# A change to a kernel

A Trainium2 kernel in raw Bass. Each change is traced through the code before it is run; then its result is given, and at the end why.

## The inputs

From the reference program:

~~~python
D_MODEL = 1024
BATCH = 1
SEQ = 256
DEPTH = 1
HEAD_DIM = 64
D_MIX = D_MODEL
GDN_HEADS = (D_MIX // 2) // HEAD_DIM
GDN_WIDTH = GDN_HEADS * HEAD_DIM
SWA_Q_HEADS = (D_MIX - GDN_WIDTH) // HEAD_DIM
SWA_KV_HEADS = 2
SWA_GROUP = SWA_Q_HEADS // SWA_KV_HEADS
SWA_WIDTH = SWA_Q_HEADS * HEAD_DIM
SWA_KV_WIDTH = SWA_KV_HEADS * HEAD_DIM
WINDOW = 128
CONV_WIDTH = 4
CHUNK = 64
D_FF = ((8 * D_MODEL // 3 + 255) // 256) * 256
PROJ_WIDTH = 4 * GDN_WIDTH + 2 * GDN_HEADS + SWA_WIDTH + 2 * SWA_KV_WIDTH
EPS = 1e-6
DEPTH_2 = 2
N_MIXERS = 2
N_HEADS = 16
HEAD_DIM_2 = D_MODEL // N_HEADS
CONV_WIDTH_2 = 3
BRANCHES = ((128, 1), (512, 4), (2048, 16))
NUM_BUCKETS = 32
MAX_DISTANCE = 2048
D_FF_2 = ((8 * D_MODEL // 3 + 255) // 256) * 256
NEG_INF = -1e30
_drawn_inputs = setup_inputs
def setup_inputs(seed=0):
    out = dict(first_inputs(seed))
    for name, value in second_inputs(seed + 1).items():
        if name != "x":
            out[name + "_2"] = value
    return out
def setup_inputs(seed=0):
    import zlib
    import numpy as np
    out = dict(_drawn_inputs(seed))
    spreads = {}
    factors = {'q_norm_w': 3.393, 'k_norm_w': 3.835, 'rel_bias_2': 3.025, 'sinks': 6.881}
    for name, (base, spread) in spreads.items():
        noise = np.random.default_rng([zlib.crc32(name.encode()), seed]).standard_normal(out[name].shape)
        drawn = base * np.exp(spread * noise) if base else spread * noise
        out[name] = __import__('jax').numpy.asarray(drawn.astype(out[name].dtype))
    for name, factor in factors.items():
        out[name] = (out[name] * factor).astype(out[name].dtype)
    return out
~~~

## The kernel

This version passes the check below. Parts that the changes do not touch are left out, as marked.

~~~python
from contextlib import ExitStack
import numpy as np
import concourse.bass as bass
from concourse import mybir
F32, F32R = mybir.dt.float32, mybir.dt.float32r
ALU, ACT, AX = mybir.AluOpType, mybir.ActivationFunctionType, mybir.AxisListType
P = 128
T = 256
TT = T // P
HALF = P // 2
D = 1024
KD = D // P
# ... lines 13 to 18 left out
RING = 3
# ... lines 20 to 24 left out
EARLY_BLOCKS = 1
W_IN, W_OUT = 0, 11
FFN_BASE = [15, 64, 113]
CONV_BASE, CONV_OUT = 48, 60
QKV_BASE, ATT_OUT = 97, 109
N_WEIGHTS = 146
MOD_START = (0, 8, 16, 20, 24)
# ... lines 32 to 38 stand in the diff
STREAM_ORDER += list(zip([r for r in range(N_WEIGHTS + MOD_TOTAL) if r not in {q for q, _, _ in STREAM_ORDER}],
                         ["mod"] * MOD_TOTAL, range(MOD_TOTAL)))
STREAM_ORDER.sort()
GATES_LAST = {6: 8, 7: 9, 8: 10, 9: 6, 10: 7}
ROW_OF = {(kind, n): r for r, kind, n in STREAM_ORDER}
LOADS = [(kind, n, ROW_OF[kind, GATES_LAST.get(n, n) if kind == "w" else n])
         for _, kind, n in STREAM_ORDER if kind == "w" or n >= MOD_START[1]]
LOAD_AT = {(kind, n): i for i, (kind, n, _) in enumerate(LOADS)}
# ... lines 47 to 50 left out
def gate_block(f, j):
    return FFN_BASE[f] + max(3 * j - 1, 0)
def down_block(f, j):
    return FFN_BASE[f] + 3 * j + (4 if j < JF - 1 else 2)
def steps_of_pe():
    at, n = {}, 0
    for w in range(FFN_BASE[0]):
        n += 1
        at[w] = n
# ... lines 60 to 79 left out
    at = {w: w % 3 for w in range(FFN_BASE[0])}
# ... lines 81 to 90 left out
CONSTS = dict(ident=P, headsel=2, ones=1, flip=P, tri=P, future=P, levels=(NEXP + 1) * P, alibi=384)
# ... lines 92 to 94 left out
    out, at = {}, 0
# ... lines 96 to 100 left out
N_FIRST = C_AT["ones"][1]
V_AT, N_VEC = columns(VECS)
BIG_LIST = [(n, "dve") for n in ("kb01", "kb23", "q01", "q23")] + [("eg", "act")] \
# ... lines 104 to 109 stand in the diff
    def __init__(self, new):
        self.x_lower_loaded = new("x_lower_loaded")
        self.x_upper_loaded = new("x_upper_loaded")
# ... lines 113 to 176 left out
        self.head_squared = new("head_squared")
        self.head_sums = new("head_sums")
        self.head_inv = new("head_inv")
        self.head_rms = new("head_rms")
        self.coef_ready = new("coef_ready")
        self.big_ready = new("big_ready")
        self.big_read_dve = new("big_read_dve")
        self.big_read_act = new("big_read_act")
# ... lines 185 to 188 left out
        self.xt_ready = new("xt_ready")
        self.x_copied = new("x_copied")
# ... lines 191 to 195 left out
        self.xtr_ready = new("xtr_ready")
        self.xc_ready = new("xc_ready")
        self.below_ready = new("below_ready")
# ... lines 199 to 223 left out
        self.v_ready = new("v_ready")
        self.scores_ready = new("scores_ready")
# ... lines 226 to 232 stand in the diff
        self.pv_hi = new("pv_hi")
        self.pv_lo = new("pv_lo")
# ... lines 235 to 247 left out
def build(nc, stream, x_in, consts_in, vectors_in, gab_in, t5_onehot, t5_log, rel_bias, out):
    t5_scratch = nc.dram_tensor("t5_scratch", (16, 384), F32, kind="Internal")
    with ExitStack() as ctx:
# ... lines 251 to 282 left out
        h_hi, h_lo = normed(0)
# ... lines 284 to 289 left out
        ident, tri, future, headsel, ones = (const(n) for n in ("ident", "tri", "future", "headsel", "ones"))
        level_mask = [consts[:, C_AT["levels"][0] + P * i:C_AT["levels"][0] + P * (i + 1)] for i in range(NEXP + 1)]
        with ExitStack() as one:
# ... lines 293 to 299 left out
            AT, X, qkT, XT = (p1(n, [P, 4, 4 * P]) for n in ("AT", "X_inv", "qkT", "XT"))
# ... lines 301 to 314 left out
            ss = p1("swa_stat", [P, 3, TT * 10])
# ... lines 316 to 318 left out
        sc1 = nt[:, 0:6, :].rearrange("p a b -> p (a b)").rearrange("p (h c) -> p h c", h=4)
# ... lines 320 to 340 left out
        sc_other = inv_b[:, 320:1856].rearrange("p (h c) -> p h c", h=4)
# ... lines 342 to 366 left out
        A = [acc[:, 512 * i:512 * (i + 1)] for i in range(4)]
        B = [ctx.enter_context(nc.psum_tensor(f"bank{i}", [P, 512], F32)) for i in range(4, 8)]
        STAT = B[2]
        mod_bank = [STAT, B[3], B[2], B[3]]
        conv_banks = [[b[:, :] for b in B[0:3]], A[0:3]]
# ... lines 372 to 378 stand in the diff
            v = block.rearrange("p (c two) -> p c two", two=2)
            return v[:, :, 0], v[:, :, 1]
# ... lines 381 to 388 left out
        def blocks_of(buf, p):
            return buf[:, 2 * p:2 * p + 2, :].rearrange("p g (i c) -> p (g i) c", c=P)
# ... lines 391 to 397 stand in the diff
        shift2 = mods[:, 24:32]
        gate1, gate2 = mods[:, 16:24], mods[:, 40:48]
# ... lines 400 to 422 left out
        def _(sp):
            def load(i):
                if i >= RING:
                    kind, n, _ = LOADS[i - RING]
# ... lines 427 to 457 left out
        def _(pool):
# ... lines 459 to 462 left out
            pool.tensor_copy(second_ident[:, :].rearrange("p (o n) -> p n o", o=2),
                             second_by_offset(ident.unsqueeze(1), 1)[:, 0]).then_inc(s.pool_zeroed, 1)
# ... lines 465 to 468 left out
            pool.wait_ge(s.head_rms, 1)
# ... lines 470 to 475 left out
            for gi in range(4):
                pool.wait_ge(s.big_read_dve, big_reads(BIG_INDEX[f"kk{gi}"], "dve"))
# ... lines 478 to 506 left out
        def _(act):
            steps = [0]
            def link(ins):
                steps[0] += 1
                ins.then_inc(s.act_step, 1)
                act.wait_ge(s.act_step, steps[0])
# ... lines 513 to 518 left out
            def hi(w):
                r = weight_load(w)
                act.wait_ge(raw_landed[r % RING], (r // RING + 1) * 16)
                if FORMER[w] is not None:
                    act.wait_ge(s.block_used, STEP[FORMER[w]])
                act.activation(high_of(w), raw_of(r), ACT.Copy).then_inc(s.hi_ready, 1)
# ... lines 525 to 532 left out
            def root(n):
                act.wait_ge(s.inv_ready, n + 1)
                act.activation(rms[:, :], inv[:, :], ACT.Sqrt).then_inc(s.rms_ready, 1)
                if n in (2, 4):
                    act.wait_ge(s.rstd_ready, ROWED.index(n) + 1)
                    act.activation(rrow[:, :], B[3][:, 256:512], ACT.Copy).then_inc(s.row_copied, 1)
            def h_high(n, ks=range(KD)):
                for k in ks:
# ... lines 541 to 543 left out
                    else:
                        act.activation(normed(n)[0][:, k, :], nt[:, k, :], ACT.Copy).then_inc(s.h_hi_ready, 1)
# ... lines 546 to 552 left out
            def mod_rows_copy(half, u):
                act.wait_ge(s.ada_used, 4 * half + 2 * u + 2)
                act.activation(mod_rows[half][u], B[u][:, :], ACT.Copy).then_inc(s.rows_copied, 1)
# ... lines 556 to 558 left out
            for q in range(4):
                act.activation(high_of(0)[:, 2 * q:2 * q + 2, :], raw_of(r)[:, 2 * q:2 * q + 2, :], ACT.Copy).then_inc(s.first_hi, 1)
# ... lines 561 to 566 left out
            act.activation(gab_wh[:, :], gab_w[:, :], ACT.Copy).then_inc(s.gab_hi, 1)
# ... lines 568 to 571 left out
            def feature(w):
                act.wait_ge(s.conv_done, w + 1)
                act.activation(dest[w], cacc.rearrange("p (a b) -> p a b", a=2), ACT.Silu).then_inc(s.feature_ready, 1)
                if w < 4:
                    act.wait_ge(s.feature_ready, w + 1)
                    act.activation(head_sq[w].rearrange("p (a b) -> p a b", a=2), dest[w], ACT.Square).then_inc(s.head_squared, 1)
            for w in range(6):
# ... lines 579 to 584 left out
                act.activation(pad[:, :, 3:259], A[w % 4].rearrange("p (a b) -> p a b", a=2), ACT.Copy).then_inc(s.pad_ready, 1)
                if w:
                    feature(w - 1)
                if w == 0:
                    act.wait_ge(s.gab_product, 1)
                    act.activation(gabT, B[0][0:16, 0:T], ACT.Copy).then_inc(s.gab_copied, 1)
# ... lines 591 to 598 left out
            def window_queries(w):
                act.wait_ge(s.block_used, w + 1)
                act.activation(qs[:, 2 * (w - 6):2 * (w - 6) + 2, :], two(A[w % 4]), ACT.Copy).then_inc(s.proj_evac, 1)
                act.activation(head_sq[w - 2], A[w % 4], ACT.Square).then_inc(s.head_squared, 1)
            def gates(w):
                act.wait_ge(s.block_used, w + 1)
                act.activation(zT[:, 2 * (w - 9):2 * (w - 9) + 2, :], two(A[w % 4]), ACT.Copy).then_inc(s.proj_evac, 1)
            hi(8)
            feature(5)
            window_queries(6)
            act.wait_ge(s.head_inv, 1)
            act.activation(hs[:, 2, :], hs[:, 1, :], ACT.Sqrt).then_inc(s.head_rms, 1)
            hi(9)
# ... lines 612 to 614 left out
            hi(10)
            act.wait_ge(s.block_used, 9)
            act.activation(ks[:, :], A[0][:, 0:256], ACT.Copy).then_inc(s.proj_evac, 1)
            act.activation(swa_vT, A[0][:, 256:512], ACT.Copy).then_inc(s.proj_evac, 1)
            act.activation(head_sq[6][:, 0:256], A[0][:, 0:256], ACT.Square).then_inc(s.head_squared, 1)
            act.wait_ge(s.big_ready, BIG_INDEX["eg"] + 1)
            act.activation(eg.rearrange("p a b -> p (a b)"), big("eg")[:, :], ACT.Exp).then_inc(s.big_read_act, 1)
# ... lines 622 to 635 stand in the diff
                for hh in hhs:
                    for part, (c0, c1) in enumerate(((0, 256), (256, 384))):
                        act.activation(sc[:, hh, c0:c1], sc[:, hh, c0:c1], ACT.Exp,
                                       bias=st[:, 1, 2 * hh + part:2 * hh + part + 1],
# ... lines 640 to 645 stand in the diff
                for hh in range(4):
                    act.wait_ge(s.ptrans_ready, 4 * a + hh + 1)
                    act.activation(pT[:, hh, :], bank[hh][:, 0:384], ACT.Copy).then_inc(s.ptrans_copied, 1)
            def pv_high(a, bank, dst):
                act.wait_ge(s.pv_ready, a + 1)
                act.activation(dst, bank.rearrange("p (a b) -> p a b", a=2), ACT.Copy).then_inc(s.pv_hi, 1)
            def compact_copy(l, p):
                act.wait_ge(s.xc_ready, 2 * (l - 1) + p + 1)
                act.activation(XC[:, p, :], B[2 + p][:, :], ACT.Copy).then_inc(s.xc_copied, 1)
            def below_copy(l, p):
                act.wait_ge(s.p_ready, 2 * (l - 1) + p + 1)
                act.activation(Pm[:, p, :], B[p][:, 0:256], ACT.Copy).then_inc(s.p_copied, 1)
            def corner_copy(p):
                act.wait_ge(s.p_ready, 2 * (NEXP - 1) + p + 1)
                act.activation(Pm6[p], B[p][HALF:P, :], ACT.Copy).then_inc(s.corner_copied, 1)
            def full_copy(n, gi, bank):
                act.wait_ge(s.xf_ready, n)
                act.activation(X[:, gi, :], bank[:, :], ACT.Copy).then_inc(s.xf_copied, 1)
            for gi in range(4):
                act.wait_ge(s.xtr_ready, gi + 1)
                act.activation(X[:, gi, :].rearrange("p (i lo hi) -> p i lo hi", lo=4, hi=32),
                               big(f"tr{gi}")[:, :].rearrange("p (i hi lo) -> p i lo hi", lo=4, hi=32), ACT.Copy).then_inc(s.x_copied, 1)
            for l in range(1, NEXP):
# ... lines 669 to 679 stand in the diff
            corner_copy(1)
# ... lines 681 to 686 stand in the diff
            act.activation(u0, B[0][:, :], ACT.Copy).then_inc(s.u_copied, 1)
            act.wait_ge(s.proj_evac, 6)
            act.activation(zT[:, :, :], zT[:, :, :], ACT.Silu).then_inc(s.gates_ready, 1)
            act.wait_ge(s.o0_ready, 1)
            for par in range(2):
                rows = slice(64 * par, 64 * par + 64)
                act.activation(oT[rows, :, 0:P], B[2 + par][rows, :].rearrange("p (a b) -> p a b", a=4), ACT.Copy).then_inc(s.o_copied, 1)
            act.wait_ge(s.vn_ready, 1)
            act.activation(vn, B[0][:, :], ACT.Copy).then_inc(s.vn_copied, 1)
            act.wait_ge(s.o1_ready, 1)
            for par in range(2):
                rows = slice(64 * par, 64 * par + 64)
                act.activation(oT[rows, :, P:T], B[par][rows, :].rearrange("p (a b) -> p a b", a=4), ACT.Copy).then_inc(s.o_copied, 1)
# ... lines 700 to 702 left out
            act.activation(os_[:, 2, :], os_[:, 1, :], ACT.Sqrt).then_inc(s.o_rms, 1)
            for i in range(2):
                act.wait_ge(s.o_gated, i + 1)
                act.activation(h_hi[:, 2 * i:2 * i + 2, :], oT[:, 2 * i:2 * i + 2, :], ACT.Copy).then_inc(s.o_hi_done, 1)
# ... lines 707 to 709 left out
            def silu(f, j, t):
# ... lines 711 to 713 left out
                act.activation(sg[:, T * t:T * t + T], B[t][:, 0:256], ACT.Silu,
                               scale=rms[:, t:t + 1] if f else 1.0).then_inc(s.silu_ready, 1)
            def hid_high(f, j):
                act.wait_ge(s.ht_ready, JF * f + j + 1)
                act.activation(hid_parts(j)[0].rearrange("p a b -> p (a b)"), B[2][:, :], ACT.Copy).then_inc(s.hid_hi_ready, 1)
            def spread(f, half):
                act.wait_ge(s.bc_ready, f + half + 1)
                act.activation(along[:, 512 * half:512 * half + 512], B[3][:, :], ACT.Copy).then_inc(s.bc_copied, 1)
# ... lines 722 to 727 left out
            def turn(n):
                link(act.activation(root_tmp[:, :], ones, ACT.Sqrt))
                for k in range(KD):
                    act.wait_ge(s.x_turned, 4 * (n - 2) + k // 2 + 1)
                    act.activation(normed(n)[0][:, k, :], turned(n, k), ACT.Identity, scale=norm_scale[n][:, k:k + 1]).then_inc(s.h_hi_ready, 1)
# ... lines 733 to 737 left out
            def ffn(f, following):
# ... lines 739 to 744 left out
                for j in range(JF):
# ... lines 746 to 748 left out
                    if f + j == 0:
                        act.wait_ge(s.h_lo_ready, 8 * 2)
                        for i, (c, t) in enumerate(BY_FEATURES):
                            act.wait_ge(s.xt_psum, i + 1)
                            act.activation(xt[:, t, 512 * c:512 * c + 512], A[2 * c + t], ACT.Copy).then_inc(s.xt_copied, 1)
# ... lines 754 to 771 left out
            for i in range(4):
# ... lines 773 to 779 left out
                act.activation(o_hi[:, 2 * i:2 * i + 2, :], yb, ACT.Copy).then_inc(s.by_hi, 1)
# ... lines 781 to 785 left out
            for i in range(5):
# ... lines 787 to 793 left out
                if i < 4:
# ... lines 795 to 797 left out
                    for t in range(TT):
                        act.activation(v2[:, i % 2, t, :], A[2][:, 256 * t:256 * t + 256], ACT.Copy, scale=rms[:, t:t + 1]).then_inc(s.v_scaled, 1)
# ... lines 800 to 807 left out
            for i, (c, t) in enumerate(BY_TOKENS):
                square_piece(6, i, c, t)
                if c:
                    act.wait_ge(s.fin_inv, t + 1)
                    act.activation(rms[:, t:t + 1], inv[:, t:t + 1], ACT.Sqrt).then_inc(s.fin_rms, 1)
            for i, (c, t) in enumerate(BY_TOKENS[0:3]):
                act.wait_ge(s.y_turned, i + 1)
                act.activation(stage[:, 4 * c:4 * c + 4, P * t:P * t + P], Bs[(2, 3, 0)[i]].rearrange("p (k c) -> p k c", k=4),
                               ACT.Copy).then_inc(s.staged_act, 1)
        @block.vector
        def _(dve):
            steps = [0]
            def link(ins):
                steps[0] += 1
                ins.then_inc(s.dve_step, 1)
                dve.wait_ge(s.dve_step, steps[0])
            def lo(w):
                dve.wait_ge(s.hi_ready, w)
                dve.tensor_tensor(low_of(w), raw_of(weight_load(w)), high_of(w), ALU.subtract).then_inc(s.lo_ready, 1)
            def accumulate(m):
                r = mod_load(m)
                part = max(i for i in range(4) if MOD_START[i] <= m)
                k = m - MOD_START[part]
                mod_acc = mod_accs[part]
                dve.wait_ge(raw_landed[r % RING], 16 * (r // RING + 1))
                if k:
                    dve.wait_ge(s.mod_accumulated, m - MOD_START[1])
                if part < 2:
                    new = mod_acc_first if k < FIRST_BLOCKS else mod_acc
                    old = mod_acc_first if k <= FIRST_BLOCKS else mod_acc
                    if k == 0:
                        dve.tensor_scalar(new, raw[:, r % RING, :], c_act[:, 0:1], None, ALU.mult).then_inc(s.mod_accumulated, 1)
                    else:
                        dve.scalar_tensor_tensor(out=new, in0=raw[:, r % RING, :], scalar=c_act[:, k:k + 1],
                                                 in1=old, op0=ALU.mult, op1=ALU.add).then_inc(s.mod_accumulated, 1)
                    return
                lower, upper = raw[:, r % RING, 0:BLOCK // 2], raw[:, r % RING, BLOCK // 2:]
                if k == 0:
                    link(dve.tensor_scalar(mod_acc, lower, c_act[:, 0:1], None, ALU.mult))
                else:
                    link(dve.scalar_tensor_tensor(out=mod_acc, in0=lower, scalar=c_act[:, 2 * k:2 * k + 1],
                                                  in1=mod_acc, op0=ALU.mult, op1=ALU.add))
                dve.scalar_tensor_tensor(out=mod_acc, in0=upper, scalar=c_act[:, 2 * k + 1:2 * k + 2],
                                         in1=mod_acc, op0=ALU.mult, op1=ALU.add).then_inc(s.mod_accumulated, 1)
            def modulation(part):
                dve.wait_ge(s.mod_summed, part)
# ... lines 854 to 862 left out
            def inverse_mean(n):
                dve.wait_ge(s.sumsq_ready, n + 1)
                link(dve.tensor_scalar(ms[:, :], B[3][:, 0:TT], 1.0 / D, EPS, ALU.mult, ALU.add))
                dve.reciprocal(inv[:, :], ms[:, :]).then_inc(s.inv_ready, 1)
# ... lines 867 to 869 left out
            def first_low(k):
                dve.wait_ge(s.h_hi_ready, k + 1)
                dve.tensor_tensor(h_lo[:, k, :], nt[:, k, :], h_hi[:, k, :], ALU.subtract).then_inc(s.h_lo_ready, 1)
# ... lines 873 to 915 left out
            def first_lows(quarters):
                r = weight_load(0)
                for q in quarters:
                    part = slice(2 * q, 2 * q + 2)
# ... lines 920 to 994 left out
            def big_read(name, ins):
                assert ("dve" == BIG_LIST[BIG_INDEX[name]][1])
                ins.then_inc(s.big_read_dve, 1)
            def wait_big(name):
                dve.wait_ge(s.big_ready, BIG_INDEX[name] + 1)
            def wait_read(name):
                dve.wait_ge(s.big_read_dve, big_reads(BIG_INDEX[name], "dve"))
# ... lines 1002 to 1009 left out
            dve.reciprocal(hs[:, 1, :], hs[:, 0, :]).then_inc(s.head_inv, 1)
            lo(9)
            hsv = hs[:, 2, :].rearrange("p (t c) -> p t c", t=TT)
            dve.wait_ge(s.head_rms, 1)
# ... lines 1014 to 1029 left out
            dve.wait_ge(s.big_read_act, big_reads(BIG_INDEX["eg"], "act"))
# ... lines 1031 to 1041 left out
            def decay(gi):
# ... lines 1043 to 1045 left out
                big_read(f"G{gi}", dve.tensor_tensor(four(DT[:, gi, :]), four(big(f"G{gi}")[:, :]),
# ... lines 1047 to 1053 left out
            for gi in range(4):
                wait_big(f"kk{gi}")
                dve.wait_ge(s.d_normed, gi + 1)
                big_read(f"kk{gi}", dve.tensor_tensor(AT[:, gi, :], big(f"kk{gi}")[:, :], DT[:, gi, :], ALU.mult))
            dve.wait_ge(s.head_sums, 2)
            link(dve.tensor_scalar(ss[:, 0, :], STAT[:, 96:116], 1.0 / HD, EPS, ALU.mult, ALU.add))
            dve.reciprocal(ss[:, 1, :], ss[:, 0, :]).then_inc(s.head_inv, 1)
# ... lines 1061 to 1070 stand in the diff
                                                    op0=ALU.mult, op1=ALU.mult))
            for i, name in enumerate(("sq01", "sq23")):
                wait_big(name)
                big_read(name, dve.scalar_tensor_tensor(out=qs[:, 2 * i:2 * i + 2, :], in0=qs[:, 2 * i:2 * i + 2, :],
                                                        scalar=qk_w[:, :], in1=two(big(name)), op0=ALU.mult, op1=ALU.mult))
            for gi in range(4):
# ... lines 1077 to 1082 stand in the diff
                    dve.wait_ge(s.scores_ready, 4 * a + hh + 1)
                    if a < 2:
                        head = 2 * a + hh // 2 + 4 * (hh % 2)
                        ins = dve.scalar_tensor_tensor(out=sc[:, hh, :], in0=const("alibi"), scalar=2.0 ** -(head + 1),
                                                       in1=bank[hh][:, 0:384], op0=ALU.mult, op1=ALU.add)
                    else:
                        ins = dve.tensor_tensor(sc[:, hh, :], t5[:, 4 * (a - 2) + hh, :], bank[hh][:, 0:384], ALU.add)
                    ins.then_inc(s.scores_biased, 1)
                    dve.wait_ge(s.scores_biased, 4 * a + hh + 1)
                    for part, (c0, c1) in enumerate(((0, 256), (256, 384))):
                        link(dve.tensor_reduce(st[:, 0, 2 * hh + part:2 * hh + part + 1], sc[:, hh, c0:c1], AX.X, ALU.max))
                c = slice(2 * hhs[0], 2 * hhs[-1] + 2)
                if a < 2:
                    sk = sink2[:, 4 * a + hhs[0]:4 * a + hhs[-1] + 1, :].rearrange("p h t -> p (h t)")
# ... lines 1097 to 1119 stand in the diff
                    dve.wait_ge(s.qt_ready, 2 * (l - 1) + p + 1)
                    for par, q in enumerate((B[p][:, 256:512], B[2 + p][:, 0:256])):
                        old, new = blocks_of_parity(now, p, par), blocks_of_parity(then, p, par)
                        if now is then:
                            dve.tensor_tensor(new[:, :, 0:HALF], old[:, :, 0:HALF], q.rearrange("p (q c) -> p q c", q=4),
                                              ALU.subtract).then_inc(s.x_updated, 1)
                        else:
# ... lines 1127 to 1142 stand in the diff
                    pv_low(0, A[0], h_lo[:, 4:6, :], h_hi[:, 4:6, :])
            for p in range(2):
                dve.wait_ge(s.qt_ready, 2 * (NEXP - 1) + p + 1)
                corner = X[0:HALF, 2 * p:2 * p + 2, :].rearrange("p g (i c) -> p (g i) c", c=P)[:, :, HALF:P]
                dve.tensor_tensor(corner, corner, B[2 + p][0:HALF, :].rearrange("p (q c) -> p q c", c=HALF),
                                  ALU.subtract).then_inc(s.xt_ready, 1)
            pv_low(1, A[0], h_lo[:, 6:8, :], h_hi[:, 6:8, :])
            lo(W_OUT + 2)
# ... lines 1151 to 1157 left out
            for _ in range(OUTPUT_BLOCKS):
                accumulate(at)
# ... lines 1160 to 1162 left out
            dve.reciprocal(os_[:, 1, :], os_[:, 0, :]).then_inc(s.o_inv, 1)
# ... lines 1164 to 1198 left out
            def turn(n, last):
# ... lines 1200 to 1214 left out
                dve.reciprocal(inv[:, :], ms[:, :]).then_inc(s.inv_ready, 1)
# ... lines 1216 to 1296 left out
            for i in range(5):
                w, a = QKV_BASE + 3 * i, i + 1
                if i:
                    softmax_max(a, Bs, sc2)
                if i < 4:
                    if i == 0:
                        lo(w + 2)
                        lo(w + 3)
                        dve.wait_ge(s.row_copied, 2)
                        link(dve.tensor_scalar(back(rrow2[:, :], TT), rrow[:, :].rearrange("p (n c) -> p n c", n=TT), HD ** -0.5, None, ALU.mult))
                    lo(w + 4)
                    dve.wait_ge(s.block_used, STEP[w])
                    for mt in range(2):
                        dve.tensor_tensor(q2[:, i % 2, mt, :].rearrange("p (n c) -> p n c", n=TT), back(A[0][:, T * mt:T * mt + T], TT),
# ... lines 1311 to 1316 stand in the diff
                    dve.tensor_tensor(k2[:, i % 2, :, :], two(A[1]), both(rrow[:, :]), ALU.mult).then_inc(s.qk_scaled, 1)
                    lo(w + 6)
                if i:
                    pv_low(a, A[3] if i < 4 else Bs[0], o_lo[:, 2 * i - 2:2 * i, :], o_hi[:, 2 * i - 2:2 * i, :])
            lo(FFN_BASE[2])
            lo(FFN_BASE[2] + 1)
            turn(5, ATT_OUT + 3)
            ffn(2, None)
            def final_stats(t):
# ... lines 1326 to 1328 left out
                dve.reciprocal(inv[:, t:t + 1], ms[:, t:t + 1]).then_inc(s.fin_inv, 1)
# ... lines 1330 to 1346 left out
        def _(pe):
# ... lines 1348 to 1489 left out
            def modulation(part, columns=range(16)):
                pe.wait_ge(s.mod_accumulated, MOD_START[part + 1] - MOD_START[1])
# ... lines 1492 to 1507 left out
            def project(w, halfway=None):
                wait_bank(w)
                if w < 2:
                    column_half(w, A[w], range(4, KD))
                else:
                    column_block(w, A[w % 4], halfway=halfway)
            for w in range(6):
                project(w)
                if w == 0:
                    pe.wait_ge(s.gab_lo, 1)
                    for k in range(KD):
                        a, b = gab_wh[:, 16 * k:16 * k + 16], gab_wl[:, 16 * k:16 * k + 16]
                        ins = three(B[0][0:16, 0:T], a, b, h_hi[:, k, :], h_lo[:, k, :], k == 0, k == KD - 1)
# ... lines 1521 to 1523 left out
                if w == 1:
                    pe.wait_ge(s.gab_copied, 1)
                    for t in range(TT):
                        ins = pe.transpose(STAT[:, 16 * t:16 * t + 16], gabT[:, P * t:P * t + P], ident[0:16, 0:16])
                    ins.then_inc(s.gab_ready, 1)
                if w == 4:
                    pe.wait_ge(s.masks_loaded, 16)
                    pe.wait_ge(s.gate_done, 1)
                    for t in range(TT):
# ... lines 1533 to 1542 stand in the diff
                before(name)
                for i, tile in enumerate(tiles):
                    for n, t in enumerate(tts):
                        for par in range(2):
                            col = coef(2 * tile + par, t)
                            ins = mm(big(name)[64 * par:64 * par + 64, width * i + P * n:width * i + P * n + P],
                                     col.broadcast_to([P, HD]), rhs, True, True)
                filled(name, ins)
            def by_token(name, src, t):
                before(name)
                for i in range(4):
                    ins = pe.transpose(big(name)[:, P * i:P * i + P], src[:, i, P * t:P * t + P], ident)
                filled(name, ins)
            def decay(gi):
                before(f"G{gi}")
                for i in range(4):
                    col = 8 * (gi // 2) + 2 * i + gi % 2
                    ins = mm(big(f"G{gi}")[:, P * i:P * i + P], g[:, col:col + 1].broadcast_to([P, P]), tri, True, True)
# ... lines 1561 to 1571 left out
            def kq_sums(w):
                pe.wait_ge(s.head_squared, w + 1)
                return head_sums(lambda i, t: head_sq[w][:, 256 * i + P * t:256 * i + P * t + P], 2, 64 + 4 * w, 16)
            def window_sums(w):
                pe.wait_ge(s.head_squared, w + 1)
# ... lines 1577 to 1602 left out
            project(9, lambda: decay(3))
# ... lines 1604 to 1607 left out
            for t in range(TT):
                ins = pe.transpose(A[3][:, P * t:P * t + P], swa_vT[:, P * t:P * t + P], ident)
# ... lines 1610 to 1621 stand in the diff
                        if a == 1:
                            pe.wait_ge(s.scores_biased, hh + 1)
                        elif a > 0:
                            pe.wait_ge(s.ptrans_copied, 4 * a - 4 + hh + 1)
                    for own in (True, False):
                        for hh in (2 * b, 2 * b + 1):
                            r = slice(64 * (hh % 2), 64 * (hh % 2) + 64)
                            if own:
                                mm(bank[hh][:, 0:256], q(b)[r, P:T], k(b)[r, 0:T], True, True)
                            else:
# ... lines 1632 to 1638 stand in the diff
                        pe.wait_ge(s.pv_lo, 1)
                    for i in range(3):
                        ins = pe.transpose(bank[hh][:, P * i:P * i + P], sc[:, hh, P * i:P * i + P], perm)
                    ins.then_inc(s.ptrans_ready, 1)
            def values(a, bank, pT, v, out=None):
# ... lines 1644 to 1648 left out
                for hh in range(4):
                    pe.wait_ge(s.ptrans_copied, 4 * a + hh + 1)
                    o = out[64 * (hh % 2):64 * (hh % 2) + 64, 256 * (hh // 2):256 * (hh // 2) + 256]
                    mm(o[:, 0:P], v(0, hh), pT[:, hh, 256:384], True, True)
                    mm(o[:, P:T], v(0, hh), pT[:, hh, 0:P], True, False)
                    ins = mm(o[:, P:T], v(1, hh), pT[:, hh, P:2 * P], False, True)
                ins.then_inc(s.pv_ready, 1)
            swa_q = lambda a: (lambda i: qs[:, 2 * a + i, :])
            swa_k = lambda i: ks[:, :]
            swa_v = lambda t, hh: vs[:, t, 64 * (hh % 2):64 * (hh % 2) + 64]
            pe.wait_ge(s.big_read_dve, big_reads(BIG_INDEX["sq23"], "dve"))
# ... lines 1660 to 1674 stand in the diff
                    ins = mm(B[2 + p][HALF * par:HALF * par + HALF, :].rearrange("p (q c) -> p q c", c=P),
                             second_ident[:, :], src, True, True)
                ins.then_inc(s.xc_ready, 1)
            def compact(l, p):
# ... lines 1679 to 1681 left out
                for q in range(4):
                    for par in range(2):
                        i = 2 * (q % 2) + par
                        ins = mm(B[2 + p][HALF * par:HALF * par + HALF, P * q:P * q + P],
                                 halves(X_of[l][:, 2 * p + q // 2, P * i:P * i + P], l)[1], ident, True, True)
# ... lines 1687 to 1726 left out
            for l in range(1, NEXP):
                for p in range(2):
                    if l > 1:
                        compact(l, p)
                    elif p:
                        pe.wait_ge(s.x_copied, 4)
                        chosen_rows(1)
# ... lines 1734 to 1745 stand in the diff
            turn_full(0, B[2])
            last_below(1)
# ... lines 1748 to 1752 left out
            transposes(1, A, sc_other, ident)
# ... lines 1754 to 1756 left out
            pe.wait_ge(s.xt_ready, 4 + 1)
# ... lines 1758 to 1771 left out
            pe.wait_ge(s.xt_ready, 4 + 2)
# ... lines 1773 to 1972 left out
def lay_out(v):
# ... lines 1974 to 2004 left out
    for _, kind, n in STREAM_ORDER:
# ... lines 2006 to 2008 left out
        part = max(i for i in range(4) if MOD_START[i] <= n)
        k, at = n - MOD_START[part], MOD_COLS[part]
# ... lines 2011 to 2051 left out
~~~

## The check

Each version is built for the chip and then run in the instruction-level simulator with its race detector on. The run must end, and the outputs must be finite and agree with the reference within bounds. A version can fail by a data race, a semaphore race, a deadlock, NaN or inf, wrong values, a read of memory that it has not written, or a refusal by the build. The simulator fills memory that was never written with NaN and refuses most reads of bytes that still belong to an earlier tile.

## Change 1, to the kernel above

~~~diff
--- before.py
+++ after.py
@@ -32,7 +32,7 @@
 MOD_COLS = (0, 2048, 4096, 5120)
 MOD_TOTAL = MOD_START[-1]
 LOOP_W = 14
-MOD_AT = ((0, 8), (9, 1), (10, 1), (W_OUT, 1 + EARLY_BLOCKS), (W_OUT + 2, 2), (LOOP_W, 7 - EARLY_BLOCKS)) + tuple((FFN_BASE[0] + 3 * j + 2, 1) for j in (2, 3, 4, 5))
+MOD_AT = ((0, 8), (9, 1), (10, 1), (W_OUT, 1 + EARLY_BLOCKS), (W_OUT + 2, 1), (LOOP_W, 8 - EARLY_BLOCKS)) + tuple((FFN_BASE[0] + 3 * j + 2, 1) for j in (2, 3, 4, 5))
 def raw_index(w):
     return w + sum(n for at, n in MOD_AT if at <= w)
 STREAM_ORDER = [(raw_index(w), "w", w) for w in range(N_WEIGHTS)]
@@ -104,6 +104,7 @@
     + [(n, "dve") for n in ["v0", "v1", "kt"] + [f"{u}{gi}" for u in ("G", "kk", "qk") for gi in range(4)]
        + ["sk", "sq01", "sq23"]] + [(f"tr{gi}", "act") for gi in range(4)]
 BIG_INDEX = {n: i for i, (n, _) in enumerate(BIG_LIST)}
+BIG_BANKS = [0, 1, 2] * 2 + [0, 1] + [3, 2, 0, 1] * 3 + [3, 2, 0] + [1, 0, 2, 1]
 def big_reads(upto, engine):
     return sum(e == engine for _, e in BIG_LIST[:upto + 1])
 class Semaphores:
@@ -226,7 +227,9 @@
         self.scores_biased = new("scores_biased")
         self.negmax_ready = new("negmax_ready")
         self.exp_ready = new("exp_ready")
+        self.sums_inverted = new("sums_inverted")
         self.probs_ready = new("probs_ready")
+        self.probs_first_ready = new("probs_first_ready")
         self.ptrans_ready = new("ptrans_ready")
         self.ptrans_copied = new("ptrans_copied")
         self.pv_ready = new("pv_ready")
@@ -372,7 +375,7 @@
         Bs = [b[:, :] for b in B]
         acc_of = [None, A, Bs, A, A, A]
         turn_banks = {2: Bs[2:4] + A[0:2], 3: A, 4: Bs[2:4] + Bs[0:2], 5: Bs[2:4] + A[0:2]}
-        BIGB = [B[0], B[1], B[3]]
+        BIGB = [B[0], B[1], B[3], A[0]]
         def halves(block, l):
             if l % 2:
                 return block[:, 0:HALF], block[:, HALF:P]
@@ -391,7 +394,7 @@
         def blocks_of_parity(buf, p, par):
             return buf[:, 2 * p:2 * p + 2, :].rearrange("p g (i two c) -> p (g i) two c", two=2, c=P)[:, :, par, :]
         def big(name):
-            return BIGB[BIG_INDEX[name] % 3]
+            return BIGB[BIG_BANKS[BIG_INDEX[name]]]
         def soft_of(a):
             return soft_other if a == 1 else soft
         norm_scale = [a1[:, :], a2[:, :], vecs("mix0"), vecs("ffn0"), vecs("mix1"), vecs("ffn1"), vecs("final")]
@@ -622,14 +625,13 @@
             for gi in range(4):
                 act.wait_ge(s.d_shifted, gi + 1)
                 act.activation(DT[:, gi, :], DT[:, gi, :], ACT.Exp).then_inc(s.d_ready, 1)
+            act.wait_ge(s.head_inv, 2)
+            act.activation(ss[:, 2, :], ss[:, 1, :], ACT.Sqrt).then_inc(s.head_rms, 1)
             gates(9)
             hi(11)
-            act.wait_ge(s.head_inv, 2)
-            act.activation(ss[:, 2, :], ss[:, 1, :], ACT.Sqrt).then_inc(s.head_rms, 1)
             act.wait_ge(s.v_transposed, 1)
             act.activation(vs[:, :, :].rearrange("p t c -> p (t c)"), A[3][:, 0:T], ACT.Copy).then_inc(s.v_ready, 1)
             gates(10)
-            hi(12)
             def exps(a, sc, hhs=range(4)):
                 st = soft_of(a)
                 act.wait_ge(s.negmax_ready, 2 * a + hhs[0] // 2 + 1 if a < 2 else a + 3)
@@ -640,6 +642,12 @@
                                        accum_out=st[:, 2, 2 * hh + part:2 * hh + part + 1]).then_inc(s.exp_ready, 1)
                 if a < 2 and hhs[-1] == 3:
                     act.activation(st[:, 3, :], st[:, 3, :], ACT.Exp).then_inc(s.exp_ready, 1)
+            def divide_first_block(a, sc):
+                act.wait_ge(s.sums_inverted, a + 1)
+                st = soft_of(a)
+                for hh in range(4):
+                    act.activation(sc[:, hh, 256:384], sc[:, hh, 256:384], ACT.Copy,
+                                   scale=st[:, 5, 2 * hh + 1:2 * hh + 2]).then_inc(s.probs_first_ready, 1)
             def probs_copy(a, bank, pT):
                 if a == 0:
                     act.wait_ge(s.row_scaled, 2)
@@ -669,11 +677,19 @@
                 for p in range(2):
                     compact_copy(l, p)
                     below_copy(l, p)
-                if l < 5:
-                    exps((l - 1) // 2, (sc1, sc_other)[(l - 1) // 2], range(2 * ((l - 1) % 2), 2 * ((l - 1) % 2) + 2))
+                if l == 1:
+                    exps(0, sc1, range(2))
+                if l == 2:
+                    exps(0, sc1, range(2, 4))
+                if l == 3:
+                    exps(1, sc_other, range(2))
+                    hi(12)
+                if l == 4:
+                    divide_first_block(0, sc1)
+                    exps(1, sc_other, range(2, 4))
                 if l == 5:
                     probs_copy(0, A, pT1)
-                    hi(13)
+                    divide_first_block(1, sc_other)
                     pv_high(0, A[0], h_hi[:, 4:6, :])
             corner_copy(0)
             full_copy(1, 0, B[2])
@@ -681,6 +697,7 @@
             full_copy(2, 2, B[3])
             full_copy(3, 1, B[0])
             full_copy(4, 3, B[1])
+            hi(13)
             probs_copy(1, A, pT1)
             pv_high(1, A[0], h_hi[:, 6:8, :])
             act.wait_ge(s.u_ready, 1)
@@ -1061,10 +1078,6 @@
             for gi in range(4):
                 wait_big(f"qk{gi}")
                 big_read(f"qk{gi}", dve.tensor_tensor(qkT[:, gi, :], big(f"qk{gi}")[:, :], DT[:, gi, :], ALU.mult))
-            for _ in range(EARLY_BLOCKS):
-                accumulate(at)
-                at += 1
-            lo(W_OUT)
             wait_big("sk")
             dve.wait_ge(s.proj_evac, 3)
             big_read("sk", dve.scalar_tensor_tensor(out=ks[:, :], in0=ks[:, :], scalar=vecs("kn_w"), in1=big("sk")[:, 0:256],
@@ -1077,6 +1090,10 @@
                 dve.wait_ge(s.x_masked, gi + 1)
                 dve.tensor_tensor(four(XT[:, gi, :]), ident.unsqueeze(1).broadcast_to([P, 4, P]), four(XT[:, gi, :]),
                                   ALU.subtract).then_inc(s.xt_ready, 1)
+            for _ in range(EARLY_BLOCKS):
+                accumulate(at)
+                at += 1
+            lo(W_OUT)
             def softmax_max(a, bank, sc, hhs=range(4)):
                 st = soft_of(a)
                 for hh in hhs:
@@ -1097,23 +1114,26 @@
                     link(dve.tensor_tensor(st[:, 0, c], st[:, 0, c], sk, ALU.max))
                     link(dve.tensor_tensor(st[:, 3, c], sk, st[:, 0, c], ALU.subtract))
                 dve.tensor_scalar(st[:, 1, c], st[:, 0, c], -1.0, None, ALU.mult).then_inc(s.negmax_ready, 1)
-            def softmax_div(a, sc):
+            def softmax_inverse(a):
                 st = soft_of(a)
                 dve.wait_ge(s.exp_ready, 8 * (a + 1) + min(a + 1, 2))
                 if a < 2:
                     link(dve.tensor_tensor(st[:, 4, :], st[:, 2, :], st[:, 3, :], ALU.add))
-                    link(dve.reciprocal(st[:, 5, :], st[:, 4, :]))
+                    dve.reciprocal(st[:, 5, :], st[:, 4, :]).then_inc(s.sums_inverted, 1)
                 else:
-                    link(dve.reciprocal(st[:, 5, :], st[:, 2, :]))
+                    dve.reciprocal(st[:, 5, :], st[:, 2, :]).then_inc(s.sums_inverted, 1)
+            def softmax_div(a, sc):
+                st = soft_of(a)
+                dve.wait_ge(s.sums_inverted, a + 1)
                 for hh in range(4):
-                    for part, (c0, c1) in enumerate(((0, 256), (256, 384))):
-                        dve.tensor_scalar(sc[:, hh, c0:c1], sc[:, hh, c0:c1], st[:, 5, 2 * hh + part:2 * hh + part + 1],
-                                          None, ALU.mult).then_inc(s.probs_ready, 1)
+                    ins = dve.tensor_scalar(sc[:, hh, 0:256], sc[:, hh, 0:256], st[:, 5, 2 * hh:2 * hh + 1], None, ALU.mult)
+                    if a >= 2:
+                        ins = dve.tensor_scalar(sc[:, hh, 256:384], sc[:, hh, 256:384], st[:, 5, 2 * hh + 1:2 * hh + 2], None, ALU.mult)
+                    ins.then_inc(s.probs_ready, 1)
             def pv_low(a, bank, dst, high):
                 dve.wait_ge(s.pv_hi, a + 1)
                 dve.tensor_tensor(dst, bank.rearrange("p (a b) -> p a b", a=2), high, ALU.subtract).then_inc(s.pv_lo, 1)
             softmax_max(0, A, sc1, range(2))
-            softmax_max(0, A, sc1, range(2, 4))
             for l in range(1, NEXP):
                 now, then = X_of[l], X_of[l + 1]
                 for p in range(2):
@@ -1127,16 +1147,17 @@
                             dve.tensor_tensor(turned_to_next(new)[:, :, :, :, 0], turned_from(old, l)[:, :, :, :, 0],
                                               q.rearrange("p (q e high) -> p q high e", q=4, high=2), ALU.subtract).then_inc(s.x_updated, 1)
                 if l == 1:
+                    softmax_max(0, A, sc1, range(2, 4))
+                if l == 2:
                     softmax_max(1, A, sc_other, range(2))
-                if l == 2:
+                if l == 3:
                     softmax_max(1, A, sc_other, range(2, 4))
-                if l == 3:
+                    softmax_inverse(0)
+                if l == 4:
                     softmax_div(0, sc1)
-                if l == 4:
                     lo(W_OUT + 1)
-                    accumulate(at)
-                    at += 1
                 if l == 5:
+                    softmax_inverse(1)
                     softmax_div(1, sc_other)
                     accumulate(at)
                     at += 1
@@ -1311,6 +1332,7 @@
                                           rrow2[:, :].rearrange("p (n c) -> p n c", n=TT), ALU.mult).then_inc(s.qk_scaled, 1)
                     lo(w + 5)
                 if i:
+                    softmax_inverse(a)
                     softmax_div(a, sc2)
                 if i < 4:
                     dve.wait_ge(s.block_used, STEP[w + 1])
@@ -1533,10 +1555,17 @@
                         mm(STAT[:, 32 + 8 * t:40 + 8 * t], tri, g[:, 8 * t:8 * t + 8], True, True)
                     mm(STAT[:, 48:56], ones.broadcast_to([P, P]), g[:, 0:8], True, True).then_inc(s.cum_ready, 1)
             def before(name):
-                u = BIG_INDEX[name] - 3
-                if u >= 0:
-                    who = BIG_LIST[u][1]
-                    pe.wait_ge(s.big_read_dve if who == "dve" else s.big_read_act, big_reads(u, who))
+                at = BIG_INDEX[name]
+                former = [u for u in range(at) if BIG_BANKS[u] == BIG_BANKS[at]]
+                if not former and BIG_BANKS[at] == 3:
+                    pe.wait_ge(s.head_squared, 7)
+                if former:
+                    u = former[-1]
+                    name, who = BIG_LIST[u]
+                    if name.startswith("tr"):
+                        pe.wait_ge(s.x_copied, int(name[2:]) + 1)
+                    else:
+                        pe.wait_ge(s.big_read_dve if who == "dve" else s.big_read_act, big_reads(u, who))
             def filled(name, ins):
                 ins.then_inc(s.big_ready, 1)
             def rows(name, coef, tiles, rhs=ident, tts=range(TT), width=T):
@@ -1610,12 +1639,18 @@
             ins.then_inc(s.v_transposed, 1)
             for t in range(TT):
                 products("qk", qT, t)
-            project(10)
             pe.wait_ge(s.head_rms, 2)
             sat = lambda h, t: ss[:, 2, 10 * t + h:10 * t + h + 1]
             rows("sk", sat, (4,))
             rows("sq01", sat, (0, 1))
             rows("sq23", sat, (2, 3))
+            project(10)
+            for gi in range(4):
+                before(f"tr{gi}")
+                pe.wait_ge(s.xt_ready, gi + 1)
+                for i in range(4):
+                    ins = pe.transpose(big(f"tr{gi}")[:, P * i:P * i + P], XT[:, gi, P * i:P * i + P], ident)
+                ins.then_inc(s.xtr_ready, 1)
             def scores(a, bank, q, k):
                 for b in range(2):
                     for hh in (2 * b, 2 * b + 1):
@@ -1632,7 +1667,9 @@
                                 mm(bank[hh][:, 256:384], q(b)[r, 0:P], k(b)[r, 0:P], True, True).then_inc(s.scores_ready, 1)
             def transposes(a, bank, sc, perm):
                 for hh in range(4):
-                    pe.wait_ge(s.probs_ready, 8 * a + 2 * hh + 2)
+                    pe.wait_ge(s.probs_ready, 4 * a + hh + 1)
+                    if a < 2:
+                        pe.wait_ge(s.probs_first_ready, 4 * a + hh + 1)
                     if a == 0:
                         pe.wait_ge(s.scores_biased, 4 + hh + 1)
                     elif a == 1 and hh == 0:
@@ -1660,15 +1697,6 @@
             pe.wait_ge(s.v_ready, 1)
             pe.wait_ge(s.proj_evac, 6)
             scores(0, A, swa_q(0), swa_k)
-            for gi in range(4):
-                if gi < 3:
-                    before(f"tr{gi}")
-                else:
-                    pe.wait_ge(s.x_copied, 1)
-                pe.wait_ge(s.xt_ready, gi + 1)
-                for i in range(4):
-                    ins = pe.transpose(big(f"tr{gi}")[:, P * i:P * i + P], XT[:, gi, P * i:P * i + P], ident)
-                ins.then_inc(s.xtr_ready, 1)
             def chosen_rows(p):
                 for par in range(2):
                     src = XT[:, 2 * p:2 * p + 2, :].rearrange("p g (i two c) -> p (g i) two c", two=2, c=P)[:, :, par, :]
@@ -1734,12 +1762,12 @@
                     else:
                         pe.wait_ge(s.x_copied, 2)
                     below(l, p)
-                if l == 1:
-                    scores(1, A, swa_q(1), swa_k)
                 if l == 5:
                     transposes(0, A, sc1, ident)
                 for p in range(2):
                     change(l, p)
+                if l == 2:
+                    scores(1, A, swa_q(1), swa_k)
                 if l == 5:
                     values(0, A, pT1, swa_v)
             last_below(0)
~~~

### Trace

1. The diff in order:
   - `MOD_AT`: one mod block moves from before weight 13 to before weight 14.
   - `BIG_BANKS` replaces `% 3`, and `BIGB` gains `A[0]`.
   - Semaphores `sums_inverted` and `probs_first_ready` are new.
   - ACT: the second `head_rms` comes before `gates(9)`; `hi(12)` moves to l=3 and `hi(13)` to after `full_copy(4)`; `divide_first_block` scales columns 256:384 of the probabilities.
   - DVE: the early `accumulate` and `lo(W_OUT)` come after the `xt_ready` loop; softmax pieces shift by a level; `softmax_div` is split; one `accumulate` goes.
   - PE: `before` is rewritten; `project(10)` comes after `sq23`, the `tr` transposes before `scores(0)`, and `scores(1)` after `change(2, p)`.

2. Stream counts. `MOD_AT` sums to 8+1+1+2+1+7+4 = 24 = `MOD_TOTAL`. Loads near the change run w10, m10, m11, w11, w12, m12, w13, m13. Do the consumers agree? DVE takes m11, w11 (early), w12 at l=4, m12 at l=5, then `lo(W_OUT + 2)` = w13, then `range(OUTPUT_BLOCKS)`. The new rows put m13..m19, seven, before w14. The definition of `OUTPUT_BLOCKS` is left out, so how many of them that loop takes cannot be confirmed. The printed order agrees with the new rows up to w13.

3. Ring of 3: w12 replaces m10, m12 replaces m11, w13 replaces w11, m13 replaces w12. ACT `hi(12)` at l=3 needs m10 consumed, which is earlier on DVE. `hi(13)` needs `lo(11)` and `hi(11)`, both issued before the level loop. DVE `lo(12)` at l=4 waits `hi_ready` 12, given by ACT at l=3. `lo(13)` comes after `pv_low(1)`, which itself needs ACT past `hi(13)`. No cycle appears.

4. Bank table. Its length is 6+2+12+3+4 = 27. `BIG_LIST` is kb01, kb23, q01, q23, eg, v0, v1, kt (0-7), G (8-11), kk (12-15), qk (16-19), sk, sq01, sq23 (20-22), tr0-3 (23-26): 27. G, kk and qk take BIGB entries 3, 2, 0, 1; sk 3, sq01 2, sq23 0; tr0-3 take 1, 0, 2, 1, meaning B[1], B[0], B[3], B[1].

5. Can G0 overwrite A[0] while keys are read, or wait forever? `head_squared` gets 4 from features, 2 from `window_queries` and the 7th from the Square of `A[0][:, 0:256]`, after both A[0] copies. The Trainium skill's PSUM page states that ScalarE's queue is strict FIFO, and this Square is last. If G0 preceded `project(8)` on PE, the wait would hang. But `big_ready` is a plain count compared with index+1, so fills follow index order, and kt (7) waits for the ACT read of eg, which ACT issues after waiting `block_used` 9. So G0 is behind `project(8)`.

6. Trips of `before`. G1 (bank 2) waits v0, G2 waits v1, G3 waits kt. kk0 waits G0, qk3 waits kk3, sk waits qk0, sq01 waits qk1, sq23 waits qk2. tr0 waits qk3, tr1 waits sq23, tr2 waits sq01, tr3 follows tr0 with `x_copied` 1. `tr` entries never raise `big_read_act`, and the `startswith("tr")` branch covers that. The reassigned `name` is local, so `filled(name, ins)` is unharmed.

7. After the `tr` fills: `below(1, 0)` writes B[0], where tr1 lay, behind `x_copied` 2. `chosen_rows(1)` writes B[3] (tr2) behind `x_copied` 4, which also frees B[1] (tr3) for `below(1, 1)`. `scores(0)` writes A[0] after the wait on all DVE reads through sq23, which includes sk, and A[1], A[2] after `proj_evac` 6. Each overwrite has a wait.

8. Does the moved `head_rms` or `project(10)` lock? ACT waits `head_inv` 2 after the DT exponentials. DVE reaches it after the kk reads (`d_normed` follows those exponentials) and `head_sums` 2. The printed run from `v_transposed` to the `head_rms` wait holds no sums, so PE raises them earlier. ACT then does `gates(9)`, `hi(11)`, the `vs` copy and `gates(10)`, which waits `block_used` 11. PE gives that after sq23, needing among others the DVE reads of qk and `head_rms` 2, which ACT gave before `gates(9)`. tr3 needs `x_copied` 1, and ACT reaches that after `gates(10)`; `project(10)` is before tr. The chain closes.

9. Levels for attention 0 and 1:
   - l=1: ACT `exps(0, range(2))` needs `negmax_ready` 1, from DVE before the loop. DVE then makes `negmax_ready` 2.
   - l=2: ACT finishes `exp_ready` 4+4+1 = 9. PE issues `scores(1)` with `scores_biased` up to 4, done at l=1. DVE makes negmax 3.
   - l=3: ACT does `exps(1, range(2))`. DVE makes negmax 4 and `sums_inverted` 1 after `exp_ready` 9.
   - l=4: ACT divides columns 256:384, `probs_first_ready` 4, then `exp_ready` 18. DVE divides 0:256, `probs_ready` 4.
   - l=5: PE `transposes(0)` needs 4, 4 and `scores_biased` 8, all available, then `change(5)`. DVE updates X, then inverts on 18. ACT waits `sums_inverted` 2 after `probs_copy(0)`, which needs only the transposes. PE `transposes(1)` needs 8 and 8.

   No wait points forward.

10. Is the split divide racy? ACT writes 256:384 and DVE 0:256 of each `sc[:, hh]`, disjoint bytes. ACT's own earlier Exp writes are complete, since `sums_inverted` followed `exp_ready`. `st[:, 5, ...]` is written before `sums_inverted` rises, and DVE itself waits for it too. A Copy with a [P,1] `scale` is a legal ACTIVATE operand; `v2` uses the same form.

11. For a >= 2, only the second `tensor_scalar` raises `probs_ready`; the first (0:256) has no increment. Could PE read 0:256 early? Both are on VectorE, and the PSUM page calls that queue strict FIFO, so the later increment follows the earlier write. DVE pipelining matters to a dependent DVE read; this reader is PE. Counts: 4 per a, final 24, matching `4 * a + hh + 1`. `softmax_inverse(a)` is called for a = 2..5 before each divide.

12. Buffers of moved work: hi(12) takes slot 0 (former block 9), hi(13) slot 1 (former 10), each guarded by `block_used`. `sc1` and `sc_other` are first written no earlier than before and last read in the same PE transposes.

13. Weighing: no printed line gives a fault. A hang from the unseen `OUTPUT_BLOCKS` cannot be ruled out; that is the main residue. The riskiest new access is G0's write into A[0], closed by `pe.wait_ge(s.head_squared, 7)`. A clean run is expected.

Verdict before the run: it passes the check (chance of passing: 82 in 100).

### Result

The version passed the check.

## Why change 1 passed

A near version failed with a data race:

~~~text
PsumBankConflict: PSUM bank conflict (core 0): PE WRITE(bank4) and the earlier Activation READ(bank4) both use PSUM bank 4, partitions 0-31, and nothing orders them: the earlier instruction is Activation instruction #89 and engine PE is only synchronized with Activation instructions through #88.
Prior Instruction I-639 : ACT Activation wait:S[xtr_ready]>=3 out=[dt.float32@X_inv_set+1024:[[2048, 128], [1, 512]]] in=[dt.float32@bank4_set:[[512, 128], [128, 4], [1, 4], [4, 32]], 0, 1, 0] func=ActivationFunctionType.Copy  update:S[x_copied]++1
[cut]
~~~

From that version to this one:

~~~diff
--- before.py
+++ after.py
@@ -33,5 +33,5 @@
 MOD_TOTAL = MOD_START[-1]
 LOOP_W = 14
-MOD_AT = ((0, 8), (9, 1), (10, 1), (W_OUT, 1 + EARLY_BLOCKS), (W_OUT + 2, 2), (LOOP_W, 7 - EARLY_BLOCKS)) + tuple((FFN_BASE[0] + 3 * j + 2, 1) for j in (2, 3, 4, 5))
+MOD_AT = ((0, 8), (9, 1), (10, 1), (W_OUT, 1 + EARLY_BLOCKS), (W_OUT + 2, 1), (LOOP_W, 8 - EARLY_BLOCKS)) + tuple((FFN_BASE[0] + 3 * j + 2, 1) for j in (2, 3, 4, 5))
 def raw_index(w):
     return w + sum(n for at, n in MOD_AT if at <= w)
@@ -105,5 +105,5 @@
        + ["sk", "sq01", "sq23"]] + [(f"tr{gi}", "act") for gi in range(4)]
 BIG_INDEX = {n: i for i, (n, _) in enumerate(BIG_LIST)}
-BIG_BANKS = [0, 1, 2] * 2 + [0, 1] + [3, 2, 0, 1] * 3 + [3, 2, 0] + [1, 2, 0, 1]
+BIG_BANKS = [0, 1, 2] * 2 + [0, 1] + [3, 2, 0, 1] * 3 + [3, 2, 0] + [1, 0, 2, 1]
 def big_reads(upto, engine):
     return sum(e == engine for _, e in BIG_LIST[:upto + 1])
@@ -692,5 +692,4 @@
                     divide_first_block(1, sc_other)
                     pv_high(0, A[0], h_hi[:, 4:6, :])
-                    hi(13)
             corner_copy(0)
             full_copy(1, 0, B[2])
@@ -699,4 +698,5 @@
             full_copy(3, 1, B[0])
             full_copy(4, 3, B[1])
+            hi(13)
             probs_copy(1, A, pT1)
             pv_high(1, A[0], h_hi[:, 6:8, :])
~~~

The easiest place to break is the reuse of the banks that hold the `tr` transposes when level 1 begins. `BIG_BANKS` ends in `[1, 0, 2, 1]`, so tr0 to tr3 lie in B[1], B[0], B[3], B[1]. For l=1, p=0 PE waits only `pe.wait_ge(s.x_copied, 2)` before `below`, whose product lies in B[0]. ACT's second copy is the read of tr1, so that wait covers B[0]. tr2 in B[3] and tr3 in B[1] are covered by the wait for 4 that precedes `chosen_rows(1)`.

The near version ended in `[1, 2, 0, 1]`, which put tr2 in B[0]. The message shows that read: ACT waiting `xtr_ready` >= 3, input bank4 (B[0]), with PE synchronized only through the ACT instruction before it. A wait for two copies does not cover a third. The PE instruction is cut off; likely it is `below(1, 0)`, whose body is left out.

The deciding rule is that a PE write and an ACT read of one bank and quadrant need an order. It comes from the message, and the Trainium skill's PSUM page says the same. The other two differences, `MOD_AT` and the place of `hi(13)`, do not touch this pair.

The trace in hindsight. The forecast was right. Step 7 decided it: it set "behind `x_copied` 2" against tr1 and 4 against tr2 and tr3, the very pairing the near version lacks. Step 13 ranked G0's write to A[0] as riskiest; the near run broke elsewhere. One clause is false: step 9 says that `probs_copy(0)` "needs only the transposes", but its printed body first waits `act.wait_ge(s.row_scaled, 2)` when `a == 0`, and no printed line shows what raises that count. The pass shows that this wait is met. Recounted: 27 table entries, former banks in step 6, `exp_ready` 9 and 18, `proj_evac` 6. Step 2 leaves the left-out `OUTPUT_BLOCKS` open, and step 7 rests on the unprinted body of `below`. Steps 5 and 11 infer completion from "strict FIFO", which the PSUM page gives as queue order. The pass settles the hang doubt over `OUTPUT_BLOCKS` and shows that the checker accepts steps 5 and 11; it does not show chip behaviour.

To carry over. When a table reassigns PSUM banks among staged transposes, match each bank's next PE write to the exact count its wait demands, and check that this count includes the last read of that bank.
